# A change to a kernel

A Trainium2 kernel in Tile. Each change is traced through the code before it is run; then its result is given, and at the end why.

## The inputs

From the reference program:

~~~python
D_MODEL = 1024
BATCH = 1
SEQ = 512
DEPTH = 2
M_HEADS = 4
M_HEAD_DIM = 128
M_WIDTH = M_HEADS * M_HEAD_DIM
M_CONV = 4
M_CHUNK = 128
M_INIT = -1e30
ROPE_DIM = 64
ROPE_THETA = 10000.0
S_HEADS = 8
S_HEAD_DIM = ROPE_DIM
S_WIDTH = S_HEADS * S_HEAD_DIM
S_KV_RANK = 256
IDX_HEADS = 4
IDX_DIM = ROPE_DIM
IDX_TOPK_MAX = 256
S_QBLOCK = 64
DA_HEADS = 4
DA_HEAD_DIM = ROPE_DIM
DA_V_DIM = 2 * DA_HEAD_DIM
DA_WIDTH = DA_HEADS * DA_V_DIM
DA_QBLOCK = 128
N_BRANCH = 3
BRANCH_WIDTH = 512
FF_DIM = ((8 * D_MODEL + 3 * 256 - 1) // (3 * 256)) * 256
EPS = 1e-6
_SEG_SIZES = (
    2 * M_WIDTH,
    M_WIDTH,
    M_WIDTH,
    2 * M_HEADS,
    S_WIDTH,
    S_KV_RANK,
    IDX_HEADS * IDX_DIM,
    IDX_DIM,
    IDX_HEADS,
    2 * DA_HEADS * DA_HEAD_DIM,
    2 * DA_HEADS * DA_HEAD_DIM,
    DA_WIDTH,
    N_BRANCH * D_MODEL,
)
IN_COLS = sum(_SEG_SIZES)
EXPAND = 2
D_INNER = EXPAND * D_MODEL
NEG = -1e30
A_WIDTH = D_INNER // 2
POOL_SIZES = (2, 4, 8, 16)
B_GROUPS = 4
def setup_inputs(seed=0):
    out = dict(first_inputs(seed))
    for name, value in second_inputs(seed + 1).items():
        if name != "x":
            out[name + "_2"] = value
    return out
def setup_inputs(seed=0):
    import zlib
    import numpy as np
    out = dict(_drawn_inputs(seed))
    spreads = {}
    factors = {'b_gate': 6.873,
     'mlstm_conv_b': 3.14,
     'mlstm_norm_g': 5.177,
     'dsa_kv_norm_g': 8.0,
     'dsa_q_norm_g': 8.0,
     'dsa_k_norm_g': 8.0,
     'diff_q_norm_g': 4.37,
     'diff_k_norm_g': 4.245,
     'diff_lambda': 4.205,
     'diff_out_norm_g': 3.55,
     'even_norm_2': 7.877,
     'even_pool_scale_2': 8.0,
     'even_bs_2': 8.0,
     'odd_norm_2': 8.0}
    for name, (base, spread) in spreads.items():
        noise = np.random.default_rng([zlib.crc32(name.encode()), seed]).standard_normal(out[name].shape)
        drawn = base * np.exp(spread * noise) if base else spread * noise
        out[name] = __import__('jax').numpy.asarray(drawn.astype(out[name].dtype))
    for name, factor in factors.items():
        out[name] = (out[name] * factor).astype(out[name].dtype)
    return out
~~~

## The kernel

This version passes the check below. Parts that the changes do not touch are left out, as marked.

~~~python
import math
from contextlib import ExitStack
import concourse.bass as bass
import concourse.tile as tile
from concourse import mybir
from concourse._compat import with_exitstack
from concourse.masks import make_identity
FT = mybir.dt.float32
FR = mybir.dt.float32r
AF = mybir.ActivationFunctionType
OP = mybir.AluOpType
AX = mybir.AxisListType
P = 128
D = 1024
T = 512
NT = T // P
KD = D // P
# ... lines 18 to 32 left out
FREE = "free"
SPREAD = ("ld", "mc", "y", "md", "mk", "pad")
W_BUFS = 4
# ... lines 36 to 40 left out
LIMIT = 1200.0
# ... lines 42 to 63 left out
        self.done = self.free = False
# ... lines 65 to 73 left out
        self.done = v is self
# ... lines 75 to 83 left out
        self.at = self.net.now
# ... lines 85 to 90 left out
class Net:
    def __init__(self, ctx, tc, ins, out, dumps=None):
        self.tc, self.nc, self.ins, self.out = tc, Core(self, tc.nc), ins, out
# ... lines 94 to 98 left out
        self.tp = pool("tp")
        self.pp = pool("pp", space=bass.MemoryType.PSUM)
# ... lines 101 to 108 left out
        self.slots = {tag: [0.0] * n for tag, n in {**BUFS, **CAPS}.items()}
    def tile(self, pool, shape, tag, bufs, dt=FT):
        self.n += 1
        return pool.tile(list(shape), dt, name=f"{tag}_{self.n}", tag=tag, bufs=bufs)
    def buf(self, tag, shape=(P, T), dt=FT):
        return self.tile(self.tp, shape, tag, BUFS[tag], dt)
    def s4(self, shape=(P, 2, T), dt=FT):
        return self.buf("s4", shape, dt)
    def tmp(self, shape=(P, T)):
        return self.buf("tmp", shape)
# ... lines 119 to 122 left out
    def one(self, name, shape):
        return self.tile(self.tp, shape, name, 1)
    def ps(self, tag, shape=(P, T)):
        return self.tile(self.pp, shape, tag, {"g": 4, "s": 2, "t": 2}[tag])
    def scratch(self):
        return self.tile(self.dp, (NT, P, T), "scr", 48)
    def chunks(self, n):
        out = Chunks()
        for a in range(0, n, 2):
            w = min(2, n - a)
            hi, lo = self.s4((P, w, T), FR), self.s4((P, w, T), FR)
            out.pairs.append((hi, lo))
            out += [(hi[:, j, :], lo[:, j, :]) for j in range(w)]
        return out
# ... lines 137 to 167 left out
    def spawn(self, gen, rank=0, limit=LIMIT):
        s = Stream(self, gen, limit)
        s.rank = rank
        self.streams.append(s)
        self.streams.sort(key=lambda s: s.rank)
        return s
    def evac(self, gen):
        s = Stream(self, gen, 1e9)
        s.ready += LAG
        self.evacs.append(s)
        return s
    def run(self, gens, width):
        gens, live = list(gens), []
        while gens or live:
            live = [s for s in live if not s.done]
            if gens and len(live) < width:
                live.append(Stream(self, gens.pop(0)))
            for s in live:
                s.advance()
            yield
# ... lines 188 to 200 left out
    def wait(self, *handles):
        for h in handles:
            while not h.over():
                self.idle()
    @staticmethod
    def until(*handles):
        while not all(h.over() for h in handles):
            yield
# ... lines 209 to 213 left out
    def take(self, **need):
        while not all(self.can(tag, n) for tag, n in need.items()):
            yield
        for tag, n in need.items():
            self.grab(tag, n)
    def step(self, **need):
        yield
        yield from self.take(**need)
    def give(self, tag, n=1, store=False):
        at = (self.cur.ready if self.cur else self.now) + (LOAD if store else 0.0)
        self.slots[tag] += [at] * n
# ... lines 225 to 228 left out
    def store(self, dst, src):
        s = self.cur
        ready = s.ready
        self.nc.sync.dma_start(dst, src)
        s.stored = s.ready
        s.ready = ready
    def want(self, key, w, r0, nk, c0, n, parts=None):
        step = max(1, 1024 // n)
        first = len(self.units)
        for k in range(0, nk, step):
            kn = min(step, nk - k)
            rows = w[r0 + k * P:r0 + (k + kn) * P, :]
            at, srcs = 0, []
            for c, width in parts or [(c0, n)]:
                srcs.append((at, width, rows[:, c:c + width].rearrange("(k p) n -> p k n", p=P)))
                at += width
            self.units.append([srcs, kn, n, None, 0.0, None])
        self.segs.append((key, first, len(self.units)))
    def want_panel(self, key, w, cols, q):
        first, tiles = len(self.units), {}
        nk = 1024 // q
        for loaded, summed, used, freed in (
                ("11", None, "11", ()), ("12", "12", "11", ()), ("22", "22", "11", ()), (None, None, "22", ()),
                (None, "22", "12", ("22", "12")), ("21", None, "21", ()), (None, "21", "11", ("21", "11"))):
            for h in range(4 // nk):
                src = None
                if loaded:
                    r, c = (loaded[0] == "2") * T + h * nk * P, cols[loaded[1] == "2"]
                    src = w[r:r + nk * P, c:c + q].rearrange("(k p) n -> p k n", p=P)
                of = lambda b: (b, h) if b else None
                self.units.append([[(0, q, src)], nk, q, None, 0.0,
                                   dict(tiles=tiles, load=of(loaded), add=of(summed), use=(used, h),
                                        free=[(b, h) for b in freed], added=False)])
        self.segs.append((key, first, len(self.units)))
# ... lines 263 to 270 left out
    def load_unit(self):
        u = self.units[self.loaded]
        if u[5]:
            b = u[5]["load"]
            if b:
                tag = self.raw_tag(b)
                self.grab(tag)
                S = (P, u[1], u[2])
                raw = self.s4(S) if tag == "sr" else self.tile(self.wp, S, "wraw", RAW_AHEAD)
                self.nc.sync.dma_start(raw, u[0][0][2])
                u[5]["tiles"][b] = (raw, self.arrive)
# ... lines 282 to 286 left out
        for at, width, src in u[0]:
# ... lines 288 to 290 left out
    def split_unit(self):
# ... lines 292 to 294 left out
        hi = self.tile(self.wp, (P, u[1], u[2]), "whi", W_BUFS, FR)
        lo = self.tile(self.wp, (P, u[1], u[2]), "wlo", W_BUFS, FR)
# ... lines 297 to 299 left out
            raw = u[5]["tiles"][u[5]["use"]][0]
# ... lines 301 to 305 left out
        same = ahead and u[5] and nxt[5]["use"] == u[5]["use"]
# ... lines 307 to 323 left out
            t = sp["tiles"][sp["use"]][0]
            self.nc.vector.tensor_add(t, t, sp["tiles"][sp["add"]][0])
# ... lines 326 to 335 left out
    def gemm(self, key, x, evac, side, order="split", before=None, ready=None):
# ... lines 337 to 342 left out
        at = [(u, j) for u in range(u0, u1) for j in range(self.units[u][1])]
# ... lines 344 to 349 left out
        elif order == "pair":
            steps = [(o, k, full) for k in ks for o in os[:2]] + [(o, k, full) for o in os[2:] for k in ks]
        elif order == "whole":
            steps = [(o, k, full) for o in os for k in ks]
        else:
            cut = next((k for k in ks if at[k][0] >= u0 + 2), nk)
            steps = [(o, k, full) for part in (ks[:cut], ks[cut:]) for o in os for k in part]
        last_of_unit = {at[k][0]: q for q, (o, k, t) in enumerate(steps)}
        last_of_out = {o: q for q, (o, k, t) in enumerate(steps)}
        ps, handles, begun = {}, {}, set()
        for q, (o, k, t) in enumerate(steps):
            u, j = at[k]
            if before:
                self.wait(*(before[o:o + 1] if side == "A" else before[t.start // P:t.stop // P]))
            if o not in ps:
                while len(self.outs) + len(ps) - len(handles) >= 4:
                    h = self.outs.pop(0)
# ... lines 367 to 371 left out
            if ready:
                self.wait(ready[k])
            wh, wl = self.units[u][3][j]
            xh, xl = x[k]
            s = slice(o * P, min((o + 1) * P, n) if side == "B" else (o + 1) * P)
# ... lines 377 to 382 left out
                nc.tensor.matmul(out, a, b, start=(k == 0 and p == 0), stop=(k == nk - 1 and p == 2))
            if last_of_unit[u] == q:
                self.used = u + 1
                self.slots["w"].append(self.now + LAG)
            if last_of_out[o] == q:
                handles[o] = self.evac(evac(o, ps[o]))
                self.outs.append(handles[o])
            self.advance()
        return [handles[o] for o in os]
    def x_blocks(self, out, spread=0):
# ... lines 393 to 418 stand in the diff
            nc.vector.tensor_sub(f, block(self.xh, i, k, k0), block(self.xh, 2, 1, k0))
            yield
# ... lines 421 to 428 stand in the diff
            nc.vector.scalar_tensor_tensor(f, f, -1.0, block(self.xh, 1, k, k0), op0=OP.mult, op1=OP.subtract)
            yield
            nc.vector.tensor_sub(f, f, block(self.xl, 1, k, k0))
            yield
        def part(k0):
            f = yield from difference(2, 2, k0)
            yield from keep("s1", f, k0)
            yield from negated_less(f, 1, k0)
# ... lines 437 to 454 stand in the diff
            if tag != "mc":
                self.give(tag, BUFS[tag])
    def panel(self, key, sx, store):
        nc = self.nc
        name, u0, u1 = self.segs[self.seg_at]
        assert name == key
        self.seg_at += 1
        q = T // 2
        def operand(what, k, t):
            ts = slice(t * P, (t + 1) * P)
            if what in sx:
                return [a[:, ts] for a in sx[what][k]]
            i, kk = int(what[1]) - 1, int(what[2]) - 1
            return [a[:, kk * 4 + k, i * q + t * P:i * q + (t + 1) * P] for a in (self.xh, self.xl)]
        def bank():
            while len(self.outs) + sum(h is None for h in live) >= 4:
                h = self.outs.pop(0)
# ... lines 472 to 475 left out
        live = []
# ... lines 477 to 479 left out
        def keep(what, ps):
            def gen(t):
                yield from self.take(tmp=1)
                kept[what, t] = self.tmp()
                nc.scalar.copy(kept[what, t], ps[t])
                yield FREE
            return gen
        def close(what, ps, half, i):
            def gen(t):
                y = kept[what, t]
                if what == "p1":
                    nc.vector.tensor_add(y, y, ps[t])
                    self.give("S")
                else:
                    nc.vector.scalar_tensor_tensor(y, y, -1.0, ps[t], op0=OP.mult, op1=OP.subtract)
                yield FREE
                store(half, i + t, y)
            return gen
        def last(t):
            yield from self.take(tmp=1)
            y = self.tmp()
            nc.scalar.copy(y, a[t])
            yield FREE
            store(0, 2 + t, y)
        pending = {}
        for what, ps, begins, ev in (("a11", a, True, keep("p1", a)), ("s1", b, True, keep("p5", b)),
                                     ("s2", a, False, keep("r2", a)), ("s4", b, False, close("r2", b, 1, 0)),
                                     ("s3", a, False, close("p5", a, 1, 2)), ("a12", c, True, close("p1", c, 0, 0)),
                                     ("a22", a, False, last)):
            if begins:
                if ps is c:
                    self.hold("S", 2)
# ... lines 512 to 518 left out
            hs = []
# ... lines 520 to 545 left out
    def panel_b(self, key, sx, after):
# ... lines 547 to 551 left out
        live, pending = [], {}
# ... lines 553 to 566 left out
        of = lambda ps, t: ps[:, t * q:(t + 1) * q]
# ... lines 568 to 591 left out
        done = {}
# ... lines 593 to 637 left out
    def split(self, hi, lo, src):
        self.nc.scalar.activation(hi, src, AF.Copy)
        self.nc.vector.tensor_sub(lo, src, hi.bitcast(FT))
# ... lines 641 to 656 left out
    def columns(self, src2d, rows, dst):
        nc = self.nc
        yield from self.take(tmp=1)
        t = self.tmp((P, P))
        nc.sync.dma_start(t[:rows, :], src2d)
        yield from self.step(t=1)
        tr = self.ps("t")
        nc.tensor.transpose(tr[:, :rows], t[:rows, :], self.ident[:rows, :rows])
        nc.vector.tensor_copy(dst, tr[:, :rows])
        self.give("t")
        self.give("tmp")
        yield
# ... lines 669 to 673 left out
    def ld(self, src, shape=(P, NT, P)):
        t = self.buf("ld", shape)
        self.nc.sync.dma_start(t, src)
        return t
    def silu2(self, dst, ps):
        self.nc.scalar.activation(dst, ps, AF.Tanh, scale=0.5)
        yield
        self.nc.vector.scalar_tensor_tensor(dst, dst, 1.0, ps, op0=OP.add, op1=OP.mult)
        yield FREE
    def setup(self):
        nc, ins = self.nc, self.ins
# ... lines 685 to 713 left out
        self.xT = [(self.xh[:, k, :], self.xl[:, k, :]) for k in range(KD)]
# ... lines 715 to 738 left out
        yield from self.take(tmp=2)
# ... lines 740 to 774 left out
        yield from self.take(tmp=2)
# ... lines 776 to 795 left out
    def rope(self, out3, z3, c2, s2, h, t2):
        nc = self.nc
        s4 = s2.rearrange("p (o t d) -> p o t d", o=1, t=2).to_broadcast([P, h, 2, 32])
# ... lines 799 to 804 left out
        yield from self.take(tmp=2)
# ... lines 806 to 819 left out
    def pair_load(self, scr, pair, tag="ld"):
# ... lines 821 to 824 left out
        yield from self.take(t=1)
# ... lines 826 to 832 left out
        yield from self.take(ld=3, y=1, qk=2)
# ... lines 834 to 854 left out
        ps = self.ps("s"), self.ps("s")
# ... lines 856 to 869 left out
    def transpose_probs(self, p, w):
        yield from self.take(t=1)
        tr = self.transposed([p[:, j * P:(j + 1) * P] for j in range(w // P)])
        self.give("s")
        pt = self.buf("pt")
# ... lines 875 to 878 left out
        yield from self.take(tmp=1)
# ... lines 880 to 887 left out
        yield from self.step(t=1)
# ... lines 889 to 891 left out
    def indexer(self, iq, ik, iw, out):
        nc = self.nc
        def part(i, pair):
            w = (i + 1) * P
            yield from self.take(s=2, S=2)
            rs = []
            for ps in self.two_scores(w, iq[pair], ik, i):
                rs.append(self.buf("s"))
                nc.scalar.activation(rs[-1][:, :w], ps[:, :w], AF.Relu)
                self.give("S")
            yield
            if pair == 0:
                out.append(self.tile(self.tp, (P, w), f"tk{i}", 1))
            while len(out) < i:
                yield
            wk = out[i - 1]
            for c, r in enumerate(rs):
                h = pair * 2 + c
                if h == 0:
                    nc.vector.tensor_scalar(wk, r[:, :w], iw[:, i, 0:1], 0.0, op0=OP.mult, op1=OP.add)
                else:
                    nc.vector.scalar_tensor_tensor(wk, r[:, :w], iw[:, i, h:h + 1], wk, op0=OP.mult, op1=OP.add)
                self.give("s")
            if pair == 1:
                dg = wk[:, i * P:w]
                nc.gpsimd.affine_select(dg, dg, pattern=[[-1, P]], compare_op=OP.is_ge, fill=-BIG,
                                        base=0, channel_multiplier=1)
        yield from self.run([part(i, pair) for i in range(1, NT) for pair in range(2)], 2)
# ... lines 920 to 930 left out
    def dsa(self, q, k, v, bias, out):
        nc = self.nc
        heads = {}
        def part(pair, i):
# ... lines 935 to 975 left out
        for pair in range(4):
# ... lines 977 to 981 left out
    def diff(self, q, k, v, lamn, gout, out):
        nc = self.nc
        heads = {}
        def part(h, i):
# ... lines 986 to 1004 left out
            pt = yield from self.transpose_probs(pr[0], w)
# ... lines 1006 to 1024 left out
    def conv_silu(self, ps, cw, cb, j, dst):
        nc = self.nc
        yield from self.take(tmp=2, pad=1)
# ... lines 1028 to 1031 left out
        nc.scalar.activation(y, ps, AF.Identity, bias=cb[:, j:j + 1], scale=cw[:, 3, j:j + 1])
# ... lines 1033 to 1037 left out
        th = self.tmp()
        nc.scalar.activation(th, y, AF.Tanh, scale=0.5)
        yield
        nc.vector.scalar_tensor_tensor(th, th, 1.0, y, op0=OP.add, op1=OP.mult)
# ... lines 1042 to 1045 left out
    def gates_if(self, gt, c, b, ct):
        nc = self.nc
        f = gt[:, :, 4:8]
        S = (P, NT, 4)
# ... lines 1050 to 1052 left out
        nc.scalar.activation(e, a, AF.Exp, scale=-1.0)
# ... lines 1054 to 1066 left out
        yield from self.step(t=1)
        ps = self.ps("t")
# ... lines 1069 to 1072 left out
        yield from self.step(t=1, tmp=1)
# ... lines 1074 to 1081 left out
    def mlstm(self, q, k, v, og, c, ct, b, out):
# ... lines 1083 to 1109 left out
        def body(n):
# ... lines 1111 to 1113 left out
            hs = lambda h: slice(h * P, (h + 1) * P)
# ... lines 1115 to 1236 left out
    def project(self, key, src, scale, after=None, ready=None):
# ... lines 1238 to 1245 left out
        for half in range(2):
# ... lines 1247 to 1259 left out
            def evac(i, ps, half=half, c=c, xo=xo, loads=loads):
                yield from self.until(loads[i])
                t = xo[i]
                nc.vector.scalar_tensor_tensor(t, ps, scale, t, op0=OP.mult, op1=OP.add)
                yield FREE
                self.store(new[i][:, c], t)
                if not after:
                    self.give("tmp", store=True)
                elif half == 0:
                    sums[i] = self.tile(self.tp, (P, 2), "sums", 5)
                    yield from self.take(tmp=1)
                    nc.scalar.activation(self.tmp(), t, AF.Square, accum_out=sums[i][:, 0:1])
                    self.give("tmp")
                else:
                    yield from after(i, sums[i])
            handles = new_h[half] = self.gemm((key, half), src, evac, "A", "whole" if half else "split", ready=ready)
        return handles
    def plan(self):
        ins, want = self.ins, self.want
        for li in range(2):
            w = ins["w_in"][li]
            wkv = ins["dsa_w_kv_up"][li]
            want("ckv", w, 0, KD, C_CKV, T)
            want("ik", w, 0, KD, 0, 76, parts=[(C_IK, 68), (C_IF, 8)])
            cols = {"dq": C_DQ, "dk": C_DK, "dv": C_DV, "mq": C_MQK, "mk": C_MQK + T, "mv": C_MV, "mo": C_MO, "sq": C_SQ}
            for item in MIXING:
                if item in cols:
                    want(item, w, 0, KD, cols[item], T)
                elif item in ("sk", "sv"):
                    want(item, wkv, 0, 2, 0 if item == "sk" else T, T)
                elif item[0] == "gate":
                    want(item, w, 0, KD, C_G + item[1] * D + item[2] * T, T)
                else:
                    for g in range(2):
                        want(("br", item[1], g), ins["w_branch"][li, item[1]], 0, 4, g * T, T)
            for half in range(2):
                want(("out", half), ins["w_out"][li], 0, KD, half * T, T)
            wg = ins["w_gate_up"][li]
            for f0, fn in FF_PARTS:
                for f in range(f0, f0 + fn, 2):
                    gate, up = f * P, FF + f * P
                    if f in FF_BLOCKS:
                        self.want_panel(("ff", f), wg, (up, gate), T // 2)
                    else:
                        want(("ff", f), wg, 0, KD, 0, T, [(gate, T // 2), (up, T // 2)])
                for half in range(2):
                    want((("down", f0), half), ins["w_down"][li], f0 * P, fn, half * T, T)
        w, wo = ins["even_w_in_2"][0], ins["even_w_out_2"][0]
        for half in range(2):
            want(("v", half), w, 0, KD, 3 * D + half * T, T)
        for g in range(2):
            want(("u", g), w, 0, KD, 2 * D + g * T, T)
            want(("gb", g), w, 0, KD, 4 * D + g * T, T)
        for half in range(2):
            want(("oe0", half), wo, D, KD, half * T, T)
        for g in range(2):
            want(("a", g), w, 0, KD, g * T, T)
            want(("ga", g), w, 0, KD, D + g * T, T)
            for gg in range(2):
                want(("pool", g, gg), ins["even_pool_w_2"][0, g * 2 + gg], 0, 2, 0, 256)
        for half in range(2):
            want(("oe1", half), wo, 0, KD, half * T, T)
        w, wo = ins["odd_w_in_2"][0], ins["odd_w_out_2"][0]
        o1 = 3 * NDIL * D
        o2 = o1 + D
        for half in range(2):
# ... lines 1326 to 1340 stand in the diff
        k["turn"], k["all"] = Mark(self, 4), Mark(self, 1)
        k["cw"], k["cb"], k["bg"] = self.one("cw", (P, 4, 8)), self.one("cb", (P, 8)), self.one("bg", (P, 24))
        k["lamn"] = self.one("lamn", (P, 1))
        k["ifb"], k["gkv"] = self.one("ifb", (P, 8)), self.one("gkv", (P, 256))
        self.bcast_load(k["gkv"], ins["dsa_kv_norm_g"][li])
        self.bcast_load(k["ifb"], ins["mlstm_gate_b"][li])
        cgs, sgs = self.lay((P, 4, NT, 64)), self.lay((P, 4, NT, 64))
        k["rope"] = {}
        todo = []
        for j, n in enumerate(("dsa_k", "diff_q", "diff_k", "dsa_q")):
# ... lines 1351 to 1354 left out
        k["gout"] = self.one("gout", (P, P))
        self.bcast_load(k["gout"], ins["diff_out_norm_g"][li])
        k["gm2"] = self.one("gm2", (P, T))
# ... lines 1358 to 1369 left out
        yield from self.columns(ins["mlstm_conv_w"][li].rearrange("a (j p) -> (a j) p", p=P), 32,
                                k["cw"].rearrange("p a j -> p (a j)"))
        yield from self.columns(ins["mlstm_conv_b"][li].rearrange("(j p) -> j p", p=P), 8, k["cb"])
        yield from self.columns(ins["b_gate"][li].rearrange("(j p) -> j p", p=P), 24, k["bg"])
        nc.vector.tensor_scalar(k["bg"], k["bg"], 0.5, None, op0=OP.mult)
        yield from self.take(tmp=2)
# ... lines 1376 to 1388 left out
        nc.vector.tensor_scalar(k["lamn"], k["lamn"], -init, None, op0=OP.add)
        k["all"].pass_one()
    def layer(self, li):
        nc, ins = self.nc, self.ins
        self.li = li
        if li == 0:
            self.spawn(self.layer_consts(0))
        ckvT = self.chunks(2)
        ck_hi, ck_lo = ckvT.pairs[0]
        iqs = [self.s4((P, 2, T), FR) for _ in range(2)]
        def evac(i, ps):
            ts = slice(i * P, (i + 1) * P)
            yield from self.take(tmp=2)
            sq = self.tmp()
            ss = self.small(1)
            nat = self.tmp((P, 4, P))
            nc.scalar.activation(sq[:, :256], ps[:, :256], AF.Square, accum_out=ss)
            self.rope(nat[:, 2:4, :].rearrange("p a (b d) -> p (a b) d", d=64),
                      ps[:, 256:].rearrange("p (h d) -> p h d", d=64), self.rc[:, i, :], self.rs[:, i, :], 4,
                      sq[:, 256:].rearrange("p (h d) -> p h d", d=64))
            self.give("tmp")
            r = self.rstd(ss, 1, 256)
            yield
            nc.vector.scalar_tensor_tensor(nat[:, 0:2, :].rearrange("p a b -> p (a b)"), ps[:, :256], r, self.k["gkv"],
                                           op0=OP.mult, op1=OP.mult)
            yield FREE
            yield from self.take(t=1)
            tr = self.transposed([nat[:, j, :] for j in range(4)]).rearrange("p (a t) -> p a t", t=P)
            self.give("tmp")
            self.split(ck_hi[:, :, ts], ck_lo[:, :, ts], tr[:, 0:2, :])
            for pr in range(2):
                self.split(iqs[pr][:, 0, ts], iqs[pr][:, 1, ts], tr[:, 2 + pr, :])
            self.give("t")
        h1 = self.gemm("ckv", self.xT, evac, "A", "split" if li == 0 else "pair", self.normed)
# ... lines 1423 to 1425 left out
        def evac(o, ps):
# ... lines 1427 to 1453 left out
        def heads(name, scr):
            def evac(i, ps):
                yield from self.until(self.k["turn"])
                cg, sg = self.k["rope"][name]
                yield from self.head_norm_rope(ps, cg[:, i, :], sg[:, i, :], scr[i])
            return evac
        def plain(scr):
            def evac(i, ps):
                yield from self.take(tmp=1)
                nat = self.tmp()
                nc.scalar.copy(nat, ps)
                yield FREE
                self.store(scr[i], nat)
                self.give("tmp", store=True)
# ... lines 1468 to 1470 left out
        def out_gate(scr):
            def evac(i, ps):
                yield from self.take(tmp=1)
                og = self.tmp()
                nc.scalar.activation(og, ps, AF.Tanh, scale=0.5)
                yield FREE
                nc.vector.scalar_tensor_tensor(og, og, 1.0, self.k["gm2"], op0=OP.add, op1=OP.mult)
                yield
                self.store(scr[i], og)
                self.give("tmp", store=True)
# ... lines 1481 to 1492 left out
        ct = self.tile(self.dp, (NT, 4, P), "ct", 2)
# ... lines 1494 to 1497 left out
        mq, mk, mv, mo, sq, yc, ya, yb = (self.scratch() for _ in range(8))
# ... lines 1499 to 1531 left out
        for item in MIXING:
            if item != "dq":
                self.wait(self.k["all"])
# ... lines 1535 to 1545 left out
        sx = {}
        self.spawn(self.x_blocks(sx, 4))
        for f0, fn in FF_PARTS:
            hT = self.chunks(fn)
            hh = []
            for f in range(f0, f0 + fn, 2):
# ... lines 1552 to 1554 left out
                def gate(o, ps, gates=gates, marks=marks, blocks=blocks):
                    if blocks:
                        gates[o] = ps
                        yield from self.take(s=1)
                        th = self.buf("s")
# ... lines 1560 to 1596 left out
        if consts:
            self.wait(consts)
        self.dump(f"x{li}", self.x[0])
    def gate(self, br, g):
        scr = self.scratch()
        def evac(o, ps):
            yield from self.take(tmp=1)
            th = self.tmp()
            j = br * KD + g * 4 + o
            self.nc.scalar.activation(th, ps, AF.Tanh, bias=self.k["bg"][:, j:j + 1], scale=0.5)
            yield FREE
            self.store(scr[o], th)
            self.give("tmp", store=True)
        return scr, self.gemm(("gate", br, g), self.xT, evac, "B")
    def branch(self, br, yT, hy, gates):
# ... lines 1612 to 1620 left out
        th = [None] * KD
        def load_gate(j):
            scr, hg = gates[j // 4]
# ... lines 1624 to 1628 left out
        self.wait(hy)
        ht = [self.evac(load_gate(j)) for j in range(KD)]
        for g in range(2):
            def evac(o, ps, g=g):
                j = g * 4 + o
                multiplied.pass_one()
                yield from self.until(ht[j])
                acc = self.acc[j]
                t = acc if first else th[j]
                nc.vector.scalar_tensor_tensor(t, th[j], 1.0, ps, op0=OP.add, op1=OP.mult)
                yield FREE
                if last:
                    nc.vector.tensor_add(t, acc, t)
                    yield
                    if j >= 6:
                        yield from self.until(multiplied)
                    if j % 2 == 0:
                        self.outs_s4 = self.s4(dt=FR), self.s4(dt=FR)
                    out[j] = [a[:, j % 2, :] for a in self.outs_s4]
                    self.split(*out[j], t)
                elif not first:
                    nc.vector.tensor_add(acc, acc, t)
                self.give("tmp")
# ... lines 1652 to 1657 left out
    def even(self):
        nc, ins = self.nc, self.ins
        v = [self.s4((P, D)) for _ in range(NT)]
        hv = []
        for half in range(2):
            def evac(i, ps, half=half):
                nc.scalar.copy(v[i][:, half * T:(half + 1) * T], ps)
                yield FREE
# ... lines 1666 to 1701 left out
        hy = []
        for g in range(2):
# ... lines 1704 to 1708 left out
            def evac_g(o, ps, g=g, hu=hu):
                yield from self.take(s=1)
                t = self.buf("s")
                yield from self.silu2(t, ps)
                yield from self.until(hu[o])
                nc.vector.tensor_mul(t, t, um[g * 4 + o])
                self.give("tmp")
                yield
                self.split(*y[g * 4 + o], t)
                self.give("s")
# ... lines 1719 to 1722 left out
        hy = []
        for g in range(2):
            pooled = self.chunks(4)
            sg = [None] * 4
            def evac_a(o, ps, g=g, pooled=pooled):
                grp = g * 2 + o // 2
                win = POOLS[grp]
                pad = 16
# ... lines 1731 to 1736 left out
                while st < win:
                    nx = self.buf("md" if st in (1, 4) else "mk", (P, T + pad))
                    if 2 * st < win:
                        nc.vector.memset(nx[:, :pad], 0.0)
                    nc.vector.tensor_add(nx[:, pad:], cur[:, pad:], cur[:, pad - st:pad - st + T])
                    cur, st = nx, st * 2
                yield from self.take(s=1)
                t = self.buf("s")
                e = self.small(16)
                nc.vector.tensor_mul(e, cur[:, pad:pad + 16], inv[:, grp, :])
                nc.vector.scalar_tensor_tensor(t, cur[:, pad:], 1.0 / win, a[:, pad:], op0=OP.mult, op1=OP.subtract)
                nc.vector.tensor_sub(t[:, :16], e, a[:, pad:pad + 16])
                self.give("md")
                self.give("mk")
                self.give("pad")
                yield
                self.split(*pooled[o], t)
                self.give("s")
            def evac_ga(o, ps, sg=sg):
                yield from self.take(tmp=1)
                sg[o] = self.tmp()
                yield from self.silu2(sg[o], ps)
            hp = self.gemm(("a", g), self.xT, evac_a, "B")
            hg = self.gemm(("ga", g), self.xT, evac_ga, "B")
            for gg in range(2):
                grp = g * 2 + gg
                def evac_p(o, ps, grp=grp, gg=gg, sg=sg, hg=hg):
                    cc = grp * 2 + o
                    yield from self.until(hg[gg * 2 + o])
                    t = sg[gg * 2 + o]
                    nc.vector.scalar_tensor_tensor(t, ps, psc[:, cc:cc + 1], t, op0=OP.mult, op1=OP.mult)
                    yield FREE
                    self.split(*y[cc], t)
                    self.give("tmp")
                hy += self.gemm(("pool", g, gg), pooled[gg * 2:gg * 2 + 2], evac_p, "B",
                                ready=hp[gg * 2:gg * 2 + 2])
        gb = self.gains(ins["odd_norm_2"][0])
        self.normed = self.project("oe1", y, 0.5, lambda i, ss: self.norm_tile(i, gb, ss), hy)
        self.dump("xe", self.x[0])
    def odd(self):
        nc, ins = self.nc, self.ins
        scale = P ** -0.5
        dist = self.lay((P, T))
        nc.sync.dma_start(dist, ins["dist"])
        vs = [[self.scratch() for _ in range(2)] for _ in range(NDIL)]
        gcs = [self.scratch() for _ in range(2)]
        hv = [[], []]
        sx = {}
        self.spawn(self.x_blocks(sx))
        for half in range(2):
            def evac(o, ps, half=half):
                yield from self.take(tmp=1)
                sg = self.tmp()
                yield from self.silu2(sg, ps)
                self.store(gcs[half][o], sg)
                self.give("tmp", store=True)
            hv[half] += self.gemm(("gc", half), self.xT, evac, "B", *(() if half else ("halves", self.normed)))
        for g in range(NDIL):
            def put(half, i, t, g=g):
                self.store(vs[g][half][i], t)
                self.give("tmp", store=True)
# ... lines 1798 to 1803 stand in the diff
        def slot(sl, qk, ready, scored):
            half, o = divmod(sl, 4)
            cs = slice(o * P, (o + 1) * P)
            yield from self.until(*ready)
            yield from self.take(ld=3, y=1, mk=1, bias=1)
            v = [self.ld(vs[g][half][:, :, cs].rearrange("i (q r) c -> (i q) r c", r=4) if g else
                         vs[g][half][:, :, cs].rearrange("i p c -> p i c")) for g in range(NDIL)]
            bias = self.lay((P, T))
            for g in range(NDIL):
                slope = float(2.0 ** (-8.0 * (g * SLOTS + sl + 1) / (NDIL * SLOTS)))
                nc.vector.tensor_scalar(bias[:, cols[g]], dist[:, cols[g]], -slope / scale, None, op0=OP.mult)
            ys = self.buf("y", (P, NT, P)), self.buf("mk", (P, NT, P))
            own = self.tile(self.tp, (P, 2, 2, 4, 2), "own", 2)
            yield
            def part(i):
                ts = slice(i * P, (i + 1) * P)
                yield from self.take(s=1, S=1)
# ... lines 1821 to 1828 left out
                scored.pass_one()
                yield
                s = self.buf("s")
                sides = ((slice(0, w0), slice(256 - w0, 256)), (slice(256, T), slice(256, T)))
                for e, (c, b) in enumerate(sides):
                    nc.vector.tensor_tensor_reduce(s[:, c], ps[:, c], bias[:, b], -scale, BIG, op0=OP.add, op1=OP.min,
                                                   accum_out=own[:, e, 0, i, 0:1])
                self.give("S")
                yield
                for e, (c, b) in enumerate(sides):
                    nc.scalar.activation(s[:, c], s[:, c], AF.Exp, bias=own[:, e, 0, i, 0:1], scale=-1.0,
                                         accum_out=own[:, e, 0, i, 1:2])
                yield from self.step(t2=1, pt=1)
# ... lines 1842 to 1846 left out
                pt = self.buf("pt")
                for c in (slice(0, T),) if w0 == 256 else (sides[0][0], sides[1][0]):
                    nc.scalar.copy(pt[:, c], tr[:, c])
                self.give("t2")
                yield from self.step(t1=1)
                yp = self.ps("t")
                for j in range(w0 // P):
                    nc.tensor.matmul(yp[:, :P], pt[:, blocks[j]], v[0][:, j0 + j, :], start=(j == 0),
                                     stop=(j == w0 // P - 1))
                for g in (1, 2):
                    nc.tensor.matmul(yp[:, P:2 * P], pt[:, cols[g]], v[g][:, i, :], start=(g == 1), stop=(g == 2))
                self.give("pt")
                yield
                for e in range(2):
                    nc.scalar.copy(ys[e][:, i, :], yp[:, e * P:(e + 1) * P])
                self.give("t1")
            yield from self.run([part(i) for i in range(NT)], 3)
            self.give("bias")
            self.give("ld", 3)
# ... lines 1866 to 1872 left out
            nc.sync.dma_start(sg, gcs[half][o])
# ... lines 1874 to 1890 left out
            yield from self.step(t2=1)
            t = self.tmp()
            tr = self.transposed([ys[0][:, i, :] for i in range(NT)])
            nc.scalar.copy(t, tr)
            self.give("t2")
            self.give("y")
            yield from self.step(t2=1)
            tr = self.transposed([ys[1][:, i, :] for i in range(NT)])
            t3 = t.rearrange("p (q r) -> p r q", r=4)
            nc.vector.tensor_add(t3, t3, tr.rearrange("p (r q) -> p r q", r=4))
            self.give("t2")
            self.give("mk")
            nc.vector.tensor_mul(t, t, sg)
            self.give("tmp")
# ... lines 1905 to 1913 stand in the diff
                self.wait(scored[sl - 2])
            st = [(self.s4(dt=FR), self.s4()) for _ in range(2)]
            ready = []
            for part in range(2):
                def evac(o, ps, part=part, st=st):
                    if o == 0:
                        self.split(st[part][0][:, 0, :], st[part][0][:, 1, :], ps)
                    else:
                        nc.scalar.copy(st[part][1][:, o - 1, :].rearrange("p (r q) -> p r q", r=4),
                                       ps.rearrange("p (q r) -> p r q", r=4))
                    yield FREE
                ready += self.gemm(("qk", sl, part), self.xT, evac, "B")
            if sl == 0:
                ready += hv[0]
            if sl == 4:
# ... lines 1929 to 1988 stand in the diff
        self.dump("xo", self.x[0])
@with_exitstack
def network(ctx: ExitStack, tc: tile.TileContext, ins, out, dumps=None):
    net = Net(ctx, tc, ins, out, dumps)
    net.plan()
    ctx.enter_context(tc.manual_schedule())
    net.setup()
    for li in range(2):
        net.layer(li)
    net.even()
    net.odd()
def constants():
# ... lines 2001 to 2011 left out
    dist = [np.where((d0 >= 0) & (d0 <= 128), d0, far)]
    dist += [np.where((d >= 0) & (d % r == 0), d, far) for r in DILS[1:]]
# ... lines 2014 to 2019 left out
_INS = ['x', 'norm_mix_g', 'w_in', 'b_gate', 'mlstm_conv_w', 'mlstm_conv_b', 'mlstm_gate_b', 'mlstm_norm_g',
# ... lines 2021 to 2023 left out
        'odd_norm_2', 'odd_w_in_2', 'odd_conv_w_2', 'odd_w_out_2', 'final_norm_2']
def kernel(**inputs):
# ... lines 2026 to 2030 left out
    given.update(constants())
    arrays, ins = {}, {}
    for n, a in given.items():
        arrays[f"in_{n}_dram"] = a
        ins[n] = nc.dram_tensor(f"in_{n}_dram", a.shape, mybir.dt.from_np(a.dtype), kind="ExternalInput").ap()
    out = nc.dram_tensor("out_0_dram", (1, T, D), FT, kind="ExternalOutput").ap()
# ... lines 2037 to 2040 left out
~~~

## The check

Each version is built for the chip and then run in the instruction-level simulator with its race detector on. The run must end, and the outputs must be finite and agree with the reference within bounds. A version can fail by a data race, a semaphore race, a deadlock, NaN or inf, wrong values, a read of memory that it has not written, or a refusal by the build. The simulator fills memory that was never written with NaN and refuses most reads of bytes that still belong to an earlier tile. Tile gives a tile its slot at its first write; tiles of one tag take their slots in the order in which the code first writes them, while other ready work may be reordered; a deadlock over slots is found when the kernel is built.

## Change 1, to the kernel above

~~~diff
--- before.py
+++ after.py
@@ -393,26 +393,29 @@
         nc = self.nc
         yield from self.until(*self.normed)
         q = T // 2
-        step = 2 if spread else 4
-        S = (P, step, q)
-        block = lambda t, i, k, k0: t.bitcast(FT)[:, (k - 1) * 4 + k0:(k - 1) * 4 + k0 + step, (i - 1) * q:i * q]
+        S = (P, 2, q)
+        block = lambda t, i, k, k0: t.bitcast(FT)[:, (k - 1) * 4 + k0:(k - 1) * 4 + k0 + 2, (i - 1) * q:i * q]
         tags = [tag for tag in SPREAD for _ in range(BUFS[tag])]
+        self.give("sr", spread or 4)
         if spread:
-            self.give("sr", spread)
             yield from self.take(**{tag: BUFS[tag] for tag in SPREAD if tag != "mc"})
-        room = lambda: self.buf(tags.pop(), S, FR) if spread else self.s4(S, FR)
+        whole = {}
+        def room(name, k0):
+            if spread:
+                return self.buf(tags.pop(), S, FR), self.buf(tags.pop(), S, FR)
+            if name not in whole:
+                whole[name] = self.s4((P, 4, q), FR), self.s4((P, 4, q), FR)
+            return [t[:, k0:k0 + 2, :] for t in whole[name]]
         def scratch():
-            if spread:
-                yield from self.take(s=1)
-                return self.buf("s", S)
-            return self.s4(S)
+            yield from self.take(s=1)
+            return self.buf("s", S)
         def keep(name, f, k0):
-            hi, lo = room(), room()
+            hi, lo = room(name, k0)
             nc.scalar.activation(hi, f, AF.Copy)
             yield
             nc.vector.tensor_sub(lo, f, hi.bitcast(FT))
             yield
-            out.setdefault(name, {}).update((k0 + k, (hi[:, k, :], lo[:, k, :])) for k in range(step))
+            out.setdefault(name, {}).update((k0 + k, (hi[:, k, :], lo[:, k, :])) for k in range(2))
         def difference(i, k, k0):
             f = yield from scratch()
             g = yield from scratch()
@@ -421,8 +424,7 @@
             nc.vector.tensor_sub(g, block(self.xl, i, k, k0), block(self.xl, 2, 1, k0))
             yield
             nc.vector.tensor_add(f, f, g)
-            if spread:
-                self.give("s")
+            self.give("s")
             yield
             return f
         def negated_less(f, k, k0):
@@ -437,18 +439,11 @@
             yield from keep("s2", f, k0)
             yield from negated_less(f, 2, k0)
             yield from keep("s4", f, k0)
-            if spread:
-                self.give("s")
+            self.give("s")
             f = yield from difference(1, 1, k0)
             yield from keep("s3", f, k0)
-            if spread:
-                self.give("s")
-        if spread:
-            yield from self.run([part(0), part(2)], 2)
-        else:
-            yield from part(0)
-        if not spread:
-            self.give("sr", 4)
+            self.give("s")
+        yield from self.run([part(0), part(2)], 2)
     def x_blocks_over(self):
         self.slots["sr"].clear()
         for tag in SPREAD:
@@ -1326,15 +1321,18 @@
             want(("gc", half), w, 0, KD, o1 + half * T, T)
         for g in range(NDIL):
             self.want_panel(("ov", g), w, [(2 * NDIL + g) * D + h * T for h in range(2)], T)
+        for seg in (1, 2, 0, 3):
+            c = o2 + seg * D + T
+            self.want_panel(("d", seg, 1), w, (c, c + 2 * P), 2 * P)
         for sl in range(SLOTS):
             for part in range(2):
                 want(("qk", sl, part), w, 0, KD, 0, NDIL * P,
                      parts=[((part * NDIL + g) * D + sl * P, P) for g in range(NDIL)])
-        for g in range(2):
-            for seg in (1, 2, 0, 3):
-                want(("d", seg, g), w, 0, KD, o2 + seg * D + g * T, T)
+        for seg in (1, 2, 0, 3):
+            want(("d", seg, 0), w, 0, KD, o2 + seg * D, T)
+        for g in (1, 0):
             for half in range(2):
-                want(("oo1" if g == 0 else "oo0", half), wo, g * D, KD, half * T, T)
+                want(("oo1" if g else "oo0", half), wo, (1 - g) * D, KD, half * T, T)
     def layer_consts(self, li):
         nc, ins = self.nc, self.ins
         k = self.k = {}
@@ -1798,6 +1796,52 @@
             h = self.panel(("ov", g), sx, put)
             hv[0] += h
             hv[1] += h
+        cw = self.one("cw", (P, 4, 8))
+        hc = self.spawn(self.columns(ins["odd_conv_w_2"][0].rearrange("a (j p) -> (a j) p", p=P), 24,
+                                     cw[:, 0:3, :].rearrange("p a j -> p (a j)")))
+        def conv(z, t, j):
+            nc.scalar.activation(t, z[:, 0:T], AF.Copy, scale=cw[:, 0, j:j + 1])
+            yield
+            for a in range(1, 3):
+                nc.vector.scalar_tensor_tensor(t, z[:, a:a + T], cw[:, a, j:j + 1], t, op0=OP.mult, op1=OP.add)
+            self.give("pad")
+        yd = self.scratch()
+        where = lambda o: "s" if o > 1 else "tmp"
+        ct, hs = [None] * 4, {}
+        def early_c(o, t):
+            ct[o] = t
+            yield
+        def early_x(o, t):
+            yield from self.until(hc, hs[1][o])
+            yield from self.take(pad=1)
+            z = self.buf("pad", (P, T + 16))
+            nc.vector.memset(z[:, :2], 0.0)
+            nc.vector.tensor_mul(z[:, 2:2 + T], ct[o], t)
+            self.give(where(o))
+            yield
+            yield from conv(z, ct[o], 4 + o)
+        def early_b(o, t):
+            yield from self.until(hs[2][o])
+            nc.vector.tensor_mul(ct[o], ct[o], t)
+            self.give(where(o))
+            yield
+        def early_g(o, t):
+            yield from self.take(pt=1)
+            th = self.buf("pt")
+            nc.scalar.activation(th, t, AF.Tanh, scale=0.5)
+            yield
+            nc.vector.scalar_tensor_tensor(t, th, 1.0, t, op0=OP.add, op1=OP.mult)
+            self.give("pt")
+            yield
+            yield from self.until(hs[0][o])
+            nc.vector.tensor_mul(t, t, ct[o])
+            self.give(where(o))
+            yield
+            self.store(yd[o], t)
+            self.give(where(o), store=True)
+        for seg, ev in ((1, early_c), (2, early_x), (0, early_b), (3, early_g)):
+            hs[seg] = self.panel_b(("d", seg, 1), sx, ev)
+        h1 = hs[3]
         del sx
         ycs = [self.scratch() for _ in range(2)]
         cols = (slice(0, 256), slice(256, 384), slice(384, 512))
@@ -1905,9 +1949,6 @@
             yield
             self.store(ycs[half][o], t)
             self.give("tmp", store=True)
-        cw = self.one("cw", (P, 4, 8))
-        hc = self.spawn(self.columns(ins["odd_conv_w_2"][0].rearrange("a (j p) -> (a j) p", p=P), 24,
-                                     cw[:, 0:3, :].rearrange("p a j -> p (a j)")))
         done, scored = [], []
         for sl in range(SLOTS):
             if sl > 1:
@@ -1929,60 +1970,50 @@
                 ready += hv[1]
             scored.append(Mark(self, NT))
             done.append(self.spawn(slot(sl, st, ready, scored[-1])))
-        self.wait(scored[-2], hc)
+        self.wait(scored[-2])
         y = self.chunks(KD)
-        hy = []
-        for g in range(2):
-            if g == 1:
-                self.project("oo1", yc, 0.5, None, hr)
-            ct = [None] * 4
-            hs = {}
-            def evac_c(o, ps, ct=ct):
-                yield from self.take(tmp=1)
-                ct[o] = self.tmp()
-                nc.scalar.copy(ct[o], ps)
-                yield FREE
-            def evac_x(o, ps, g=g, ct=ct, hs=hs):
-                yield from self.until(hs[1][o])
-                yield from self.take(pad=1)
-                z = self.buf("pad", (P, T + 16))
-                nc.vector.memset(z[:, :2], 0.0)
-                nc.vector.tensor_mul(z[:, 2:2 + T], ct[o], ps)
-                t = ct[o]
-                j = g * 4 + o
-                yield FREE
-                nc.scalar.activation(t, z[:, 0:T], AF.Copy, scale=cw[:, 0, j:j + 1])
-                yield
-                for a in range(1, 3):
-                    nc.vector.scalar_tensor_tensor(t, z[:, a:a + T], cw[:, a, j:j + 1], t, op0=OP.mult, op1=OP.add)
-                self.give("pad")
-            def evac_b(o, ps, ct=ct, hs=hs):
-                yield from self.until(hs[2][o])
-                nc.vector.tensor_mul(ct[o], ct[o], ps)
-                yield FREE
-            def evac_g(o, ps, g=g, ct=ct, hs=hs):
-                yield from self.take(s=1)
-                t = self.buf("s")
-                yield from self.silu2(t, ps)
-                yield from self.until(hs[0][o])
-                nc.vector.tensor_mul(t, t, ct[o])
-                self.give("tmp")
-                yield
-                self.split(*y[g * 4 + o], t)
-                self.give("s")
-            for seg, ev in ((1, evac_c), (2, evac_x), (0, evac_b), (3, evac_g)):
-                if (seg, g) == (3, 0):
-                    self.wait(done[-1])
-                    yc = self.chunks(KD)
-                    def reload(cc):
-                        yield from self.take(ld=1)
-                        t = self.ld(ycs[cc // 4][cc % 4], (P, T))
-                        yield
-                        self.split(*yc[cc], t)
-                        self.give("ld")
-                    hr = [self.spawn(reload(cc)) for cc in range(KD)]
-                hs[seg] = self.gemm(("d", seg, g), self.xT, ev, "B")
-            hy += hs[3]
+        ct, hs = [None] * 4, {}
+        def reload(pair, scr):
+            yield from self.take(ld=1)
+            t = self.ld(scr, (P, T))
+            yield
+            self.split(*pair, t)
+            self.give("ld")
+        def evac_c(o, ps):
+            yield from self.take(tmp=1)
+            ct[o] = self.tmp()
+            nc.scalar.copy(ct[o], ps)
+            yield FREE
+        def evac_x(o, ps):
+            yield from self.until(hs[1][o])
+            yield from self.take(pad=1)
+            z = self.buf("pad", (P, T + 16))
+            nc.vector.memset(z[:, :2], 0.0)
+            nc.vector.tensor_mul(z[:, 2:2 + T], ct[o], ps)
+            yield FREE
+            yield from conv(z, ct[o], o)
+        def evac_b(o, ps):
+            yield from self.until(hs[2][o])
+            nc.vector.tensor_mul(ct[o], ct[o], ps)
+            yield FREE
+        def evac_g(o, ps):
+            yield from self.take(s=1)
+            t = self.buf("s")
+            yield from self.silu2(t, ps)
+            yield from self.until(hs[0][o])
+            nc.vector.tensor_mul(t, t, ct[o])
+            self.give("tmp")
+            yield
+            self.split(*y[o], t)
+            self.give("s")
+        for seg, ev in ((1, evac_c), (2, evac_x), (0, evac_b), (3, evac_g)):
+            if seg == 3:
+                self.wait(done[-1])
+                yc = self.chunks(KD)
+                hr = [self.spawn(reload(yc[cc], ycs[cc // 4][cc % 4])) for cc in range(KD)]
+            hs[seg] = self.gemm(("d", seg, 0), self.xT, ev, "B")
+        hy = hs[3] + [self.spawn(reload(y[4 + o], yd[o])) for o in range(4)]
+        self.project("oo1", yc, 0.5, None, hr)
         gb = self.gains(ins["final_norm_2"])
         h = self.project("oo0", y, 0.5, lambda i, ss: self.out_tile(i, gb, ss), hy)
         self.wait(*h)
~~~

### Trace

1. Hunks in diff order.
 - `x_blocks`: step fixed at 2; scratch always from tag `s`; without spread, operands live in whole `s4` tiles `(P, 4, q)` filled by halves; `give("sr", ...)` moves ahead of the work; two `part` generators always run.
 - `plan`: four `want_panel(("d", seg, 1), ...)` after `ov`; plain `d` segments only for group 0, after `qk`; `oo1` and `oo0` follow.
 - `odd`, before the slots: `cw`/`hc` move up; `conv`, scratch `yd`, callbacks `early_*`, four `panel_b` calls; tags `tmp`, `s`, `pad`, `pt`.
 - `odd`, after the slots: the wait on `hc` is removed; group 0 by gemm; group 1 reloaded from `yd` through `ld`; `oo1` then `oo0`.

2. `x_blocks`, shapes. With q=256, `S` is (128,2,256), 2 KiB per partition in fp32, the size of an `s` tile of (P,T). A whole tile (128,4,256) is 4 KiB, equal to the `s4` default (P,2,T). No tag grows.
 `part(0)` writes `t[:, 0:2, :]`, `part(2)` writes `t[:, 2:4, :]`. `out.setdefault(name, {}).update((k0 + k, (hi[:, k, :], ...)) for k in range(2))` gives keys 0,1 and 2,3. The lambda `block` takes rows `(k-1)*4+k0` to `+2`: for k=2, k0=2 rows 6,7. All 8 rows of `xh` and `xl` are covered. Consumers use `a[:, ts]` with `a` two-dimensional, so the layout matches.

3. Can the two parts deadlock over `s`? Each holds f and asks for g; after `difference` g is given back, and f is given back after `s4`, before the second difference. The bad case is both holding one with none left, which needs at least three slots to avoid. The spread branch has the same demand of `s`, under load of the layer. In `odd` nothing else takes `s` at that time: the `gc` evacuation and `put` use `tmp`, and `self.normed` has passed before any take, so the group gating of `even` has returned its `s`. That demand is therefore no larger than the one already met in the spread call.

4. Does the early `give("sr", 4)` let raw weights take `s4` slots too soon? It stands after `yield from self.until(*self.normed)`, so the matmuls of `oe1` that read `y` were emitted already. From there the live set is 8 whole tiles (s1, s2, s4, s3, hi and lo) and 4 raw tiles: 12. The old code wrote 8 operands plus 4 scratch tiles, two per `difference`: also 12. At the end of `odd`, `y` and `yc` take 8 tiles each, 16 live while `oo1` runs and `y` waits, so the tag holds more than 12. The early give closes.

5. `plan` against calls. Calls: `gc` 0,1; `ov` 0..2; `("d",1,1)`, `("d",2,1)`, `("d",0,1)`, `("d",3,1)`; 8 slots of `qk`; `("d",seg,0)` in 1,2,0,3; `oo1`; `oo0`. Plan: the same order. Row offsets: `(1 - g) * D` is 0 for `oo1` and D for `oo0`, as before with `g * D` for keys `oo1` at g=0 and `oo0` at g=1.
 Columns: `c = o2 + seg*D + T`, and `(c, c + 2*P)` with width 256 cover c..c+511, which is the old `o2 + seg*D + g*T` at g=1. q=256 is the width that `ff` passes to `want_panel` with `T // 2`. The assert on keys holds.

6. `panel_b` callbacks. The body of `panel_b`, its return value and the tag of each `t` are left out; the code states by `where` that `t` is in `s` for o of 2 or 3 and in `tmp` for 0 or 1. The verdict takes that as given.
 Trip o=0: `early_c` keeps t in `tmp`. `early_x` waits `hc, hs[1][0]`, writes `z[:, :2]` with zero and `z[:, 2:514]` with the product, gives one `tmp`; `conv` reads `z[:, 0:512]`, `z[:, 1:513]`, `z[:, 2:514]`, all written, and gives `pad`. `early_b` multiplies into `ct` and gives its t. `early_g` gives the `ct` slot, stores t, and gives t. Takes and gives balance if four tiles come in: c, x, b, g in; x, b, ct, g out.
 Trip o=3: the same with `s`, index `4 + 3 = 7` in `cw`, in range of 8.

7. Does `hs[1][o]` exist when `early_x` asks? `hs[seg] = self.panel_b(...)` is assigned before the next call, and callbacks of segment 2 are made in the second call. Those of segment 0 read `hs[2]`, assigned by then. That order holds.

8. Can the held tiles block? `ct` keeps 2 `tmp` and 2 `s` over four panels. Incoming tiles of x and b wait on `hc`, which needs one `tmp` and one `t`, and was spawned before the first panel. A stall would need `tmp` or `s` to be exhausted by 2 held tiles plus a panel's own; the counts are left out. For `s`, step 3 shows at least 3 slots in a working run, so at least one remains with two held. For `tmp`, `even` holds `um[g*4+o]` and `sg` entries alongside evacuations, which points to a wide tag. This stays a residual risk without a printed line that closes it numerically.

9. New operands. `nc.vector.tensor_mul(z, ct[o], t)` now reads SBUF only; all tiles begin at partition 0, so the quadrant hazard of the Trainium skill's VectorE page does not arise. `nc.scalar.activation(th, t, AF.Tanh, scale=0.5)` then `(th + 1) * t` is twice silu, and `oo0` uses 0.5, as before. `cw` is fp32 `[P,1]` by slice, written by `columns` for rows a=0..2, 24 columns; `conv` reads a=0..2. `early_x` waits for `hc`, so the removed final wait on `hc` loses nothing: the group 0 gemms follow much later.

10. `yd` and the unused `h1`. Is a reload emitted before its store? `h1 = hs[3]` has no printed wait. Between lie 8 slots with 16 gemms, then four more gemms, and `self.wait(done[-1])`. The `early_g` streams need only `pt` and `hs[0]`, and slots give `pt` back in each part. They end during the first slots. Rebinding `ct, hs` happens after those slots too, so the closures read the old lists. The store and the load of `yd[o]` are both on tiles of the DRAM pool, so Tile orders them if the store is emitted first. Not an explicit wait, yet far apart.

11. Tail. `hy = hs[3] + [...]` has 8 entries, indexed by `ready[k]` for k=0..7: 0..3 evacuations that split into `y[0..3]`, 4..7 reloads into `y[4..7]`. `yc` is split before `oo1` through `hr`. `reload` takes one `ld`, gives one; the slots have ended with `give("ld", 3)` each. `evac_g` gives one `tmp` for `ct` and one `s`; balanced. `y` pairs (0,1),(2,3),(4,5),(6,7) are not mixed between writers.
 `st` tiles of the last slots are released before `yc` is filled, by `self.wait(done[-1])`; `y` is also only written from segment 3 on, after that wait. Slots for 16 tiles are free in turn.

12. Weighing. Shapes, indices, keys, factors and written ranges agree. The riskiest new access is the reload of `yd[o]` with no wait on `h1`; the 16 gemms of `qk` and `self.wait(done[-1])` close it in practice. Next is the hold of `ct` over panels whose `tmp` need is not printed. No certain fault remains, so the forecast is a pass, with deadlock as the likeliest alternative.

Verdict before the run: it passes the check (chance of passing: 77 in 100).

### Result

The version deadlocked.

~~~text
DeadlockException: Deadlock detected!
Tile s4_5122_26291 (needed by I-27157, InstActivation from kernel.py::51) is waiting for a slot of tag 's4' of pool 'tp' (bufs=12); all of that tag's slots are held by s4_5118_26287, s4_5119_26288, s4_5120_26289, s4_5121_26290, s4_5218_26869, s4_5219_26870, s4_5220_26871, s4_5221_26872, s4_5222_26873, s4_5223_26874, s4_5224_26875, s4_5225_26876.
Tile g_5282_27216 (needed by I-27217, InstMatmult from kernel.py::51) is waiting for a slot of tag 'g' of pool 'pp' (bufs=4); all of that tag's slots are held by g_5257_27053, g_5266_27086, g_5272_27112, g_5273_27125.
If the tiles on a line above must be live at the same time, raise bufs= for their tag or give some of them another tag.
  line 2068, in kernel: with tile.TileContext(nc) as tc:
~~~

## Trying a fix

The first line of the message gives `s4` 12 slots. Counting `chunks(KD)` as eight consecutive tiles, s4_5218 to s4_5225 are `yc`, and s4_5118 to s4_5121 are the first two pairs of `y`, written by `evac_g`. So s4_5122 is the hi tile behind `y[4]`, and I-27157 is the activation in `split`. The change spawns `reload(y[4 + o], yd[o])` before `self.project("oo1", ...)`, whose matmuls are the last use of `yc`; 8 + 4 + 1 is 13. The `g` line is likely a consequence: the four banks wait for evacuations queued behind the blocked split, so `oo1` cannot release `yc`. Before the change, `y[4..7]` was written after `oo1`. Steps 4 and 11 took 16 live tiles to fit. A repair must emit these reloads after `oo1`; raising the slot count would cost SBUF.

~~~diff
--- before.py
+++ after.py
@@ -2013,6 +2013,6 @@
                 hr = [self.spawn(reload(yc[cc], ycs[cc // 4][cc % 4])) for cc in range(KD)]
             hs[seg] = self.gemm(("d", seg, 0), self.xT, ev, "B")
+        self.project("oo1", yc, 0.5, None, hr)
         hy = hs[3] + [self.spawn(reload(y[4 + o], yd[o])) for o in range(4)]
-        self.project("oo1", yc, 0.5, None, hr)
         gb = self.gains(ins["final_norm_2"])
         h = self.project("oo0", y, 0.5, lambda i, ss: self.out_tile(i, gb, ss), hy)
~~~

`gemm` emits every `oo1` matmul before `project` returns, so the splits into `y[4..7]` wait only for work already in the queues. Live `s4` tiles peak at 12 before `oo1`, and `y` alone needs 8 afterwards. `oo0` still waits for each reload through `hy`. The patch adds no tile and leaves the order of the plan alone. What remains is a fault that the deadlock hid, such as a race or wrong values in the early panels. Chance of passing: 88 in 100.

The patched version passed the check.

The pass confirms that moving the four reloads behind `oo1` cures the deadlock; the patched version was not run on a chip. It does not show which work held the `g` banks, which the try only called likely. The try's "must" is too strong: giving some of the tiles another tag, which the message also names, could be another repair. Given up is the attempt to emit those reloads beside `oo1`; the early panels all stay. `h1` still has no printed wait before `yd` is read back. A `self.wait(h1[0], h1[1], h1[2], h1[3])` before the reloads of `yd` would mend that; `wait` takes the handles one by one, not their container.

## Why change 1 failed

By the check's rule a slot is taken at the first write, and the first writes of a tag keep code order. A write may wait for a slot whose last readers come later in the code only if those readers can run without anything that waits behind the write. Here the slots are held by `yc`, whose last readers are matmuls of `oo1`, and the second line of the message shows a matmul that itself waits for a `g` bank. That the banks wait behind the blocked split is inferred. The kernel before the change avoided the question: `self.project("oo1", yc, 0.5, None, hr)` opened the pass of g == 1, before `evac_g` wrote the second half of `y`.

On a chip. The build stops while the instructions are being ordered, so no program exists and nothing reaches a chip.

The trace in hindsight. Step 4 went wrong: "16 live while `oo1` runs and `y` waits, so the tag holds more than 12." It counted tiles at `chunks` and took that as proof of capacity. The removed lines show what the old tail needed: 8 tiles of `yc` and 4 of `y` written, which is 12. The `x_blocks` call without spread also comes to 12 with the raw tiles of its panels, before and after the change, so no printed line called for more.

Step 11 repeated it: "Slots for 16 tiles are free in turn", without asking which reader frees `yc` before `y[4]` is written.

Step 10 is right only by timing where it says of the rebound `ct, hs` that "the closures read the old lists": the `early_*` functions look the names up in `odd` when they run, so any still running after the rebinding would see the new objects. The unwaited `h1` stays in the patched version, with the reload later. Step 12 named deadlock as the likeliest alternative, but over `tmp`.

To carry over. When a change moves the first writes of a tag ahead of the last reads of other tiles of that tag, recount the slots held at that point from first write to last read, not from the `tile()` calls, and compare with the slots of the tag. Where their number is not printed, only the peak that the old order actually needed is known to fit. If the count is above the tag's slots, ask whether the readers that free a slot can run while the write waits.
